# A change to a kernel

A Trainium2 kernel in raw Bass. Each change is traced through the code before it is run; then its result is given, and at the end why.

## The inputs

From the reference program:

~~~python
D_MODEL = 2048
BATCH = 1
SEQ = 256
DEPTH = 1
DEC_BATCH = 8
DEC_SEQ = 8
PAST_LEN = 1024
PAGE_SIZE = 128
HEAD_DIM = 64
ATT_HEADS = (D_MODEL // 2) // HEAD_DIM
ATT_GROUPS = ATT_HEADS // 4
ATT_HPG = ATT_HEADS // ATT_GROUPS
ATT_WIDTH = ATT_HEADS * HEAD_DIM
KV_WIDTH = ATT_GROUPS * HEAD_DIM
N_BRANCH = 3
CMP_BLOCK = 32
CMP_STRIDE = 16
CMP_RATIO = CMP_BLOCK // CMP_STRIDE
CMP_HIDDEN = 256
SEL_BLOCK = 64
N_SEL = 8
WINDOW = 512
Q_BLOCK = 128
HG_KEY = 128
HG_VAL = 128
HG_HEADS = (D_MODEL // 2) // HG_VAL
HG_WIDTH = HG_HEADS * HG_VAL
HG_CHUNK = 64
MIX_WIDTH = ATT_WIDTH + HG_WIDTH
D_FF = 256 * ((8 * D_MODEL // 3 + 255) // 256)
N_BUCKETS = 32
MAX_DISTANCE = 1024
EPS = 1e-6
IN_SPLITS = (ATT_WIDTH, 2 * N_BRANCH * KV_WIDTH, N_BRANCH * ATT_HEADS,
             HG_HEADS * HG_KEY, HG_HEADS * HG_KEY, HG_WIDTH, HG_WIDTH)
D_IN = sum(IN_SPLITS)
kernel_name = 'nsa_hgrn2_macaron_decode_step'
~~~

The reference program's inputs, by name, type and shape:

~~~text
x_prompt: float32 [1, 256, 2048]
x_sample: float32 [8, 8, 2048]
cache_cmp_kv: float32 [1, 80, 128, 2, 4, 64]
cache_slc_kv: float32 [1, 80, 128, 2, 4, 64]
state_win_kv: float32 [1, 8, 512, 2, 4, 64]
state_hgrn: float32 [1, 8, 8, 128, 128]
page_table: int32 [8, 8]
rel_bias_table: float32 [32, 16]
hgrn_lower_bound: float32 [2, 1024]
norm_ffn1: float32 [1, 2048]
w_ffn1_gate_up: float32 [1, 2048, 11264]
w_ffn1_down: float32 [1, 5632, 2048]
norm_mix: float32 [1, 2048]
w_in: float32 [1, 2048, 6704]
q_norm: float32 [1, 4, 4, 64]
k_norm: float32 [1, 3, 4, 64]
w_cmp1: float32 [1, 2, 2, 1024, 256]
b_cmp1: float32 [1, 2, 256]
w_cmp2: float32 [1, 2, 256, 64]
b_cmp2: float32 [1, 2, 64]
attn_out_norm: float32 [1, 1024]
hgrn_out_norm: float32 [1, 8, 128]
w_out: float32 [1, 2048, 2048]
norm_ffn2: float32 [1, 2048]
w_ffn2_gate_up: float32 [1, 2048, 11264]
w_ffn2_down: float32 [1, 5632, 2048]
~~~

## The kernel

This version passes the check below. Parts that the changes do not touch are left out, as marked.

~~~python
from contextlib import ExitStack
import numpy as np
import concourse.bass as bass
from concourse import mybir
F32 = mybir.dt.float32
F32R = mybir.dt.float32r
I32 = mybir.dt.int32
ALU = mybir.AluOpType
ACT = mybir.ActivationFunctionType
AX = mybir.AxisListType
P = 128
D = 2048
KT = D // P
TP, NB, TS = 256, 8, 8
T = TP + NB * TS
# ... lines 16 to 25 left out
HG = 8
# ... lines 27 to 60 left out
def build(nc, io, scr):
    ctx = ExitStack()
    with ctx:
        BASE = 16512
        KB = 1024
        def at(name, off, shape, dt=F32):
            n = 4
            for d in shape[1:]:
                n *= d
            assert off * KB + n <= 207.8 * KB, (name, off, n)
            return nc.alloc_sbuf_tensor_at(name, shape, dt, offset=BASE + -(-int(off * KB) // 32) * 32)
# ... lines 72 to 83 left out
        gain_hg = at("gain_hg", 2.28125, [P, 8])
        b1c = at("b1c", 2.3125, [P, 4])
        b2k = at("b2k", 2.34375, [P, 1])
        b2v = at("b2v", 2.375, [64, HD])
        eps_c = at("eps_c", 2.625, [P, 1])
        lowb = at("lowb", 2.65625, [P, 2, HG])
        lb_t = at("lb_t", 2.71875, [P, 6, HG])
        overlap = at("overlap", 3, [64, 17])
        dgate = at("dgate", 4.0625, [1, 4])
        table = at("table", 3.09375, [33, HEADS])
        ptab = at("ptab", 3.1875, [1, NB * NPG], I32)
        mask_s = at("mask_s", 3.5, [64, 64])
        gsel = at("gsel", 3.75, [64, 4])
        caus = at("caus", 3.8125, [64, 64])
        kcs = at("kcs", 4.125, [P, 2, NB * 64])
        vcs = at("vcs", 8.125, [64, NB, G * HD])
        xt = at("xt", 16.125, [P, KT, T])
        xh = at("xh", 36.125, [P, KT, T], F32R)
        xl = at("xl", 56.125, [P, KT, T], F32R)
        wraw = at("wraw", 76.125, [P, RAW, D])
        whi = at("whi", 108.125, [P, 2, D], F32R)
        wlo = at("wlo", 124.125, [P, 2, D], F32R)
        hh = at("hh", 140.125, [P, FG, T], F32R)
        hl = at("hl", 167.625, [P, FG, T], F32R)
        proj = at("proj", 140.125, [P, 32, T])
        sq = at("sq", 195.2, [P, 4, T])
        sg = at("sg", 195.2, [P, 2, T])
        ht = at("ht", 197.75, [P, T])
        tg = at("tg", 199.05, [P, 2, T])
        tu = at("tu", 201.6, [P, T])
        sqsum = at("sqsum", 202.95, [P, T])
        rt = at("rt", 204.25, [P, T])
        rs = at("rs", 206.5, [P, T])
        hh2 = at("hh2", 36.125, [P, FG, T], F32R)
        sg2 = at("sg2", 63.75, [P, 2, T])
        ht2 = at("ht2", 66.375, [P, T])
        tg2 = at("tg2", 67.75, [P, 2, T])
        tu2 = at("tu2", 70.375, [P, T])
        rt2 = at("rt2", 73.125, [P, T])
        rs2 = at("rs2", 74.5, [P, T])
        xh2 = at("xh2", 140.125, [P, KT, T], F32R)
        xl2 = at("xl2", 160.125, [P, KT, T], F32R)
        hl2 = at("hl2", 180.125, [P, FG, T], F32R)
        sq2 = at("sq2", 180.125, [P, 4, T])
        sqsum2 = at("sqsum2", 185.25, [P, T])
        brow = at("brow", 36.125, [HEADS, C_ALL])
        w1raw = at("w1raw", 76.125, [P, 8, 2, 256])
# ... lines 131 to 137 stand in the diff
        w1l = at("w1l", 156.125, [P, 8, 2, 256], F32R)
        chh = at("chh", 172.125, [P, 8, 520], F32R)
        chl = at("chl", 188.375, [P, 8, 520], F32R)
        w2 = at("w2", 204.75, [P, 2, 2, HD])
        onehot = at("onehot", 8.125, [33, C_ALL])
        q2 = at("q2", 4.125, [P, 2, 4, T])
        chp_ = [at(f"chp{v}", 14.125 + 2.0625 * v, [P, 8, 66]) for v in range(2)]
        hcp = at("hcp", 18.25, [P, 2, 64])
        w2p = at("w2p", 18.75, [P, 2, 2, HD])
        kq_p = [at(f"kq_p{i}", 19.75 + 0.125 * i, [P, 32]) for i in range(4)]
        gsig = at("gsig", 178.125, [48, T])
        cmpx = at("cmpx", 22.125, [P, 4, T])
        vv = at("vv", 27.125, [P, 4, T])
        vcp = at("vcp", 34.125, [16, G * HD])
        gates_p = at("gates_p", 35.125, [P, 2, 48])
        kcp = at("kcp", 35.5, [P, 2, 16])
        w1p = at("w1p", 140.125, [P, 2, 2, 8, 256])
        rows_c = at("rows_c", 172.125, [P, 3, 512])
        graw = at("graw", 4.125, [48, T])
        rows_k = at("rows_k", 99.625, [P, 2, 2, 256])
        rows_s = at("rows_s", 103.625, [NB * TS, 2, 512])
        msq = at("msq", 92.125, [P, 2, T])
        mrt = at("mrt", 94.625, [P, 2, T])
        mrs = at("mrs", 97.125, [P, 2, T])
        kk = at("kk", 196.125, [P, 4, T])
        vp = at("vp", 201.125, [P, 2, 2, 256])
        gates_s = at("gates_s", 205.625, [P, 3, NB])
        gain_q8 = at("gain_q8", 205.75, [P, 8])
        tb_ = at("tb", 14.125, [P, 2, 4, 256])
        pt = at("pt", 22.125, [P, 5, 512])
        cpb = at("cpb", 32.125, [P, 2, HEADS, 16])
        scc_ = at("scc", 35.625, [P, 2, 4, 16])
        sc_ = at("sc", 180.125, [P, 2, 4, 512])
        stat_ = at("stat", 205.125, [P, 2, 64])
        bb = at("bb", 92.125, [P, NKS])
        bbr = at("bbr", 98.4375, [P, NKS])
        ss = [at(f"ss{k}", off, [P, NKS]) for k, off in enumerate((98.4375, 180.125))]
        qb = at("qb", 104.75, [P, 2, 64])
        knb = at("knb", 105.25, [P, 2, 80])
        psm = at("psm", 105.875, [P, 80])
        pcn = at("pcn", 106.1875, [P, 64])
        pg = at("pg", 106.4375, [64, P])
        st_s = [at(f"st_s{k}", 106.9375 + 0.1875 * k, [P, 40]) for k in range(2)]
        scr17 = at("scr17", 107.3125, [P, 2, 17])
        k_win = at("k_win", 14.125, [P, 4, 256])
        k_sel = at("k_sel", 188.125, [P, NPG, 256])
        s_v = at("s_v", 18.125, [P, 12, 256])
# ... lines 185 to 207 left out
        oraw = at("oraw", 76.125, [P, 4, D // 2])
        ohi = at("ohi", 108.125, [P, 2, D // 2], F32R)
        olo = at("olo", 124.125, [P, 2, D // 2], F32R)
        block = ctx.enter_context(nc.Block())
        X = lambda a: a.rearrange("p a b -> p (a b)")
        gu = lambda f, g: dict(kind="gu", f=f, g=g, n=2 * FG, body=4, size=D, m=P)
        dn = lambda f, g: dict(kind="dn", f=f, g=g, n=2 * KT, body=8, size=HALF * P, m=P)
        phases = [ph(0, g) for g in range(GROUPS) for ph in (gu, dn)]
        phases += [dict(kind="in", n=N_IN, body=1, size=KT * 48, last=True)]
        phases += [ph(1, g) for g in range(GROUPS) for ph in (gu, dn)]
        n = ev = pairs = 0
        for k, ph in enumerate(phases):
            ph["n0"], ph["ev0"], ph["pair0"] = n, ev + 4, pairs
            n += ph["n"]
            ev += {"gu": ph["n"] // 2, "dn": ph["n"] // 2, "in": ph["n"]}[ph["kind"]]
            pairs += ph["n"] // 2 if ph["kind"] == "gu" else 0
            ph["next"] = phases[k + 1]["size"] if k + 1 < len(phases) and not ph.get("last") else 0
            ph["ev1"] = ev + 4
            ph["norm"] = 0
        FFN1, MIX_IN, FFN2 = phases[:4], phases[4], phases[5:]
        FFN1[-1]["norm"] = 1
        FIRST = dict(h=(hh, hl), sg=sg, ht=ht, tg=tg, tu=tu, rs=rs)
        SECOND = dict(h=(hh2, hl2), sg=sg2, ht=ht2, tg=tg2, tu=tu2, rs=rs2)
        for ph in phases:
            ph["b"] = SECOND if ph.get("f") else FIRST
            ph["x"] = (xh2, xl2) if ph.get("f") else (xh, xl)
        NORMS = [dict(x=(xh, xl), sq=sq0, sum=sqsum0, rt=rt0, rs=rs, gain=gain1),
                 dict(x=(xh, xl), sq=sq, sum=sqsum, rt=rt, rs=rs, gain=gain_mix),
                 dict(x=(xh2, xl2), sq=sq2, sum=sqsum2, rt=rt2, rs=rs2, gain=gain2)]
        def steps(eng, ph, do):
            iters = ph["n"] // ph["body"]
            if ph["norm"]:
                for i in range(iters):
                    do(i, i == iters - 1)
                return
            if iters > 1:
                with eng.Fori(0, iters - 1) as i:
                    do(i, False)
            do(iters - 1, True)
# ... lines 247 to 254 left out
        def load_weights(sp, ph):
            def do(i, last, first=False):
                for j in range(ph["body"]):
                    a = ph["n0"] + j
                    if first and j < 2:
                        sp.wait_ge(s["o_lo"], N_OUT - 2 + 2 * j)
                    sp.wait_ge(s["lo_ready"], a + 1 + ph["body"] * i)
                    dst = wraw[:, a % RAW, 0:ph["size"]].rearrange("p (k m) -> p k m", m=ph["m"])
                    sp.dma_start(dst, w_src(ph, i, j)).then_inc(s[f"raw{a % RAW}"], 16)
            if ph is FFN2[0]:
                do(0, False, True)
                with sp.Fori(1, ph["n"] // ph["body"] - 1) as i:
                    do(i, False)
                do(ph["n"] // ph["body"] - 1, True)
            else:
                steps(sp, ph, do)
        def split_hi(act, ph, a, i, size):
            act.wait_ge(s[f"raw{a % RAW}"], 16 * (a // RAW + 1) + 16 * (ph["body"] // RAW) * i)
            act.wait_ge(s["tile_done"], a + 1 + ph["body"] * i)
            act.activation(whi[:, a % 2, 0:size], wraw[:, a % RAW, 0:size], ACT.Copy).then_inc(s["hi_ready"], 1)
        def split_lo(dve, ph, a, i, size):
            dve.wait_ge(s["hi_ready"], a + 1 + ph["body"] * i)
            dve.tensor_tensor(wlo[:, a % 2, 0:size], wraw[:, a % RAW, 0:size], whi[:, a % 2, 0:size].bitcast(F32),
                              ALU.subtract).then_inc(s["lo_ready"], 1)
        def size_after(ph, j, last):
            return ph["next"] if last and j == ph["body"] - 1 else ph["size"]
        def act_phase(act, ph):
            def do(i, last):
                for j in range(ph["body"]):
                    a = ph["n0"] + j
                    if size := size_after(ph, j, last):
                        split_hi(act, ph, a + 1, i, size)
                    if ph["kind"] == "gu" and j % 2 == 0:
                        k = ph["pair0"] + j // 2
                        act.wait_ge(s["tg_ready"], k + 1 + 2 * i)
                        act.wait_ge(s["ev"], ph["ev0"] - 1 + j // 2 + 2 * i)
                        act.activation(ph["b"]["sg"][:, k % 2, :], ph["b"]["tg"][:, k % 2, :], ACT.Silu
                                       ).then_inc(s["sg_ready"], 1)
                    if ph["norm"] and j % 2:
                        q = j // 2
                        m = 4 * i + q
                        act.wait_ge(s["ev"], ph["ev0"] + m + 1)
                        act_split_x(act, ph["norm"], m)
                        act.wait_ge(s["nsum"], KT * ph["norm"] + m + 1)
                        act.activation(NORMS[ph["norm"]]["sq"][:, q, :], xt[:, m, :], ACT.Square).then_inc(s["nsq"], 1)
            steps(act, ph, do)
        def dve_phase(dve, ph):
            def do(i, last):
                for j in range(ph["body"]):
                    a = ph["n0"] + j
                    if size := size_after(ph, j, last):
                        split_lo(dve, ph, a + 1, i, size)
                    kind = ph["kind"]
                    b = ph["b"]
                    if kind == "gu" and j % 2 == 0:
                        k = ph["pair0"] + j // 2
                        dve.wait_ge(s["tile_done"], a + 3 + ph["body"] * i)
                        dve.tensor_tensor(b["tg"][:, k % 2, :], bank[j][:, 0:T], b["rs"][:, :], ALU.mult
                                          ).then_inc(s["tg_ready"], 1)
                    elif kind == "gu":
                        k = ph["pair0"] + j // 2
                        f = 2 * i + j // 2
                        ht_, (h_hi, h_lo) = b["ht"], b["h"]
                        dve.wait_ge(s["tile_done"], a + 3 + ph["body"] * i)
                        dve.scalar_tensor_tensor(out=b["tu"][:, :], in0=bank[j][:, 0:T], scalar=0.5, in1=b["rs"][:, :],
                                                 op0=ALU.mult, op1=ALU.mult).then_inc(s["h_step"], 1)
                        dve.wait_ge(s["sg_ready"], k + 1 + 2 * i)
                        dve.wait_ge(s["h_step"], 3 * k + 1 + 6 * i)
                        dve.tensor_tensor(ht_[:, :], b["tu"][:, :], b["sg"][:, k % 2, :], ALU.mult
                                          ).then_inc(s["h_step"], 1)
                        dve.wait_ge(s["h_step"], 3 * k + 2 + 6 * i)
                        dve.tensor_copy(h_hi[:, bass.ds(f, 1), :], ht_[:, :].unsqueeze(1)).then_inc(s["h_step"], 1)
                        dve.wait_ge(s["h_step"], 3 * k + 3 + 6 * i)
                        dve.tensor_tensor(h_lo[:, bass.ds(f, 1), :], ht_[:, :].unsqueeze(1),
                                          h_hi[:, bass.ds(f, 1), :].bitcast(F32), ALU.subtract).then_inc(s["ev"], 1)
                    elif kind == "dn" and j % 2:
                        m = 4 * i + j // 2
                        dve.wait_ge(s["tile_done"], a + 3 + ph["body"] * i)
                        dve.tensor_tensor(xt[:, bass.ds(m, 1), :], xt[:, bass.ds(m, 1), :],
                                          bank[j // 2][:, 0:T].unsqueeze(1), ALU.add).then_inc(s["ev"], 1)
                        if ph["norm"] and m:
                            dve_split_x(dve, ph["norm"], m - 1)
            dve.wait_ge(s["ev"], ph["ev0"])
            steps(dve, ph, do)
# ... lines 339 to 351 stand in the diff
                    b = bank[j // 2 if kind == "dn" else j][0:ph["m"], 0:T]
                    h, lo_ = ph["b"]["h"] if kind == "dn" else ph["x"]
# ... lines 354 to 360 stand in the diff
                            end = k == kts - 1 and w is wlo and not (kind == "dn" and j % 2 == 0)
# ... lines 362 to 369 stand in the diff
        def dve_split_x(dve, k, t):
            hi, lo = NORMS[k]["x"]
            dve.wait_ge(s["nxh"], KT * k + t + 1)
            dve.scalar_tensor_tensor(out=lo[:, t, :], in0=xt[:, t, :], scalar=NORMS[k]["gain"][:, t:t + 1],
                                     in1=hi[:, t, :].bitcast(F32), op0=ALU.mult, op1=ALU.subtract).then_inc(s["nxl"], 1)
        def act_norm(act, k):
            act.wait_ge(s["nss"], k + 1)
            act.activation(NORMS[k]["rt"][:, :], bank[6][:, 0:T], ACT.Sqrt, scale=1.0 / D, bias=eps_c[:, 0:1]
                           ).then_inc(s["nrt"], 1)
        def pe_norm(pe, k):
            pe.wait_ge(s["nsum"], KT * (k + 1) + 4)
            pe.matmul(bank[6][:, 0:T], ones[:, :], NORMS[k]["sum"][:, :], start=True, stop=True).then_inc(s["nss"], 1)
        def pool_squares(pool, k):
            if k == 1:
                pool.wait_ge(s["ev"], FFN1[-1]["ev0"])
            if k == 2:
                pool.wait_ge(s["x_lo"], KT)
            total, sq_ = NORMS[k]["sum"], NORMS[k]["sq"]
            pool.memset(total[:, :], 0.0).then_inc(s["zeroed"], 1)
            pool.wait_ge(s["zeroed"], (1, 2, 4)[k])
            for t in range(KT):
                pool.wait_ge(s["nsq"], KT * k + t + 1)
                pool.wait_ge(s["nsum"], KT * k + 4 + t)
                pool.tensor_tensor(total[:, :], total[:, :], sq_[:, t % 4, :], ALU.add).then_inc(s["nsum"], 1)
                if k == 1 and t % 4 == 3:
                    pool.dma_start(scr["x"][:, t - 3:t + 1, :], xt[:, t - 3:t + 1, :]).then_inc(s["x_out"], 16)
        def dve_norm(dve, k):
            dve.wait_ge(s["nrt"], k + 1)
            dve.reciprocal(NORMS[k]["rs"][:, :], NORMS[k]["rt"][:, :]).then_inc(s["nrs"], 1)
            dve.wait_ge(s["nrs"], k + 1)
        TOK = [(0, P), (P, P), (2 * P, NB * TS)]
        def pe_compress(pe, v, et):
            if et == 0:
                pe.wait_ge(s["w1p_ld"], 48)
                pe.wait_ge(s["chp_set"], 2 + 8 * (v + 1))
                pe.wait_ge(s["g_p"], 1)
                if v:
                    pe.wait_ge(s["c_silu"], 2 * 8 + 4)
            for r in range(2):
                for j in range(8):
                    mm = pe.matmul(bank[7][:, 64 * et:64 * et + 64], w1p[:, v, r, j, et * P:(et + 1) * P],
                                   chp_[v][:, j, r:r + 64], start=(r, j) == (0, 0), stop=(r, j) == (1, 7))
            mm.then_inc(s["c_h"], 1)
        def pe_compress_second(pe, u, v, hcv, w2v, nch):
            pe.wait_ge(s["c_silu"], 2 * u + 4)
            if v == 0:
                for par in range(2):
# ... lines 417 to 453 left out
        def dve_compress_scale(dve, k, nch, dst, kq):
# ... lines 455 to 457 left out
            for g2 in range(2):
                c = slice(g2 * nch, (g2 + 1) * nch)
                dve.scalar_tensor_tensor(out=dst(g2), in0=kq[0][:, c], scalar=gain_k[:, g2:g2 + 1], in1=kq[3][:, c],
                                         op0=ALU.mult, op1=ALU.mult).then_inc(s["c_kc"], 1)
# ... lines 462 to 473 left out
        UNITS_C = 8
# ... lines 475 to 479 left out
        def sync_cached(sp):
            def unit(u):
                v, i = u // 4, u % 4
                for k in range(16):
                    page = sp.value_load(ptab[0:1, 16 * i + k:16 * i + k + 1], min_val=0, max_val=cache_cmp.shape[0] - 1)
                    if k == 0 and u >= 2:
                        sp.wait_ge(s["c_lo"], 8 * (u - 1))
                    sp.dma_start(pages[u % 2][:, k].rearrange("p g j c -> p (g j c)"),
                                 cache_cmp[bass.ds(page, 1), v].rearrange("n p e -> (n p) e")
                                 ).then_inc(s[f"rows_ld{u % 2}"], 16)
            sp.dma_start(ptab[:, :], io["page_table"].rearrange("b n -> (b n)").unsqueeze(0)).then_inc(s["ld_pt"], 16)
            sp.wait_ge(s["ld_pt"], 16)
            for u in range(UNITS_C):
                unit(u)
                if u == 1:
                    sp.wait_ge(s["b_mm"], NB_ROWS)
                    sp.dma_start(xt[:, :, :], io["x_t"].rearrange("(k p) t -> p k t", p=P)).then_inc(s["ld_x"], 16)
                if u == 2:
                    for half in range(2):
                        sp.wait_ge(s["w1_lo"], 8)
                        sp.dma_start(*first_layer(1, half)).then_inc(s[f"w1_ld{half}"], 16)
        def act_first_layer(act, v, j):
            act.wait_ge(s[f"w1_ld{j // 4}"], 16 * v + 16)
            if v:
                act.wait_ge(s["c_j"], 8 * 3 + j + 1)
            act.activation(w1h[:, j], w1raw[:, j], ACT.Copy).then_inc(s["w1_hi"], 1)
        def dve_first_layer(dve, v, j):
            dve.wait_ge(s["w1_hi"], 8 * v + j + 1)
            dve.tensor_tensor(w1l[:, j], w1raw[:, j], w1h[:, j].bitcast(F32), ALU.subtract
                              ).then_inc(s["w1_lo"], 1)
        def page_columns(u, j):
            return pages[u % 2][:, :, :, j, :].rearrange("p n g c -> p g n c")
        def chunk_columns(a, j):
            return a[:, j, 0:512].rearrange("p (g n c) -> p g n c", g=G, n=16)
        def act_cached(act):
            for u in range(UNITS_C + 1):
                for t in x_tiles(u):
                    if t == 0:
                        act.wait_ge(s["ld_x"], 16)
                        act.wait_ge(s["b_out"], 16)
                        act.wait_ge(s["ld_small"], 16 * N_SMALL)
                    act_split_x(act, 0, t)
                    act.wait_ge(s["nsum"], t + 1)
                    act.activation(sq0[:, t % 4, :], xt[:, t, :], ACT.Square).then_inc(s["nsq"], 1)
                for j in range(8) if u < UNITS_C else ():
                    if u % 4 == 0:
                        act_first_layer(act, u // 4, j)
                    if j == 0:
                        act.wait_ge(s[f"rows_ld{u % 2}"], 256 * (u // 2) + 256)
# ... lines 529 to 538 stand in the diff
                    act.wait_ge(s["c_j"], 8 * u)
                    if u >= 2:
                        act.wait_ge(s["c_2"], u - 1)
                    for et in range(2):
# ... lines 543 to 548 stand in the diff
                    act_compress_square(act, u - 2, P, kq_s)
        def cached_bank(u):
            return 4 - 2 * (u % 2)
        def dve_cached(dve):
            for u in range(UNITS_C + 2):
                if u == 2:
                    dve.wait_ge(s["ld_small"], 16 * N_SMALL)
                for t in x_tiles(u):
                    dve_split_x(dve, 0, t)
                for j in range(8) if u < UNITS_C else ():
                    if u % 4 == 0:
                        dve_first_layer(dve, u // 4, j)
# ... lines 561 to 569 stand in the diff
                if 2 <= u < 6:
                    if u > 2:
                        dve.wait_ge(s["c_kc"], 2 * (u - 2))
# ... lines 573 to 578 stand in the diff
                if u >= 2:
                    pe.wait_ge(s["c_silu"], 2 * u)
                for j in range(8):
                    if u % 4 == 0:
                        pe.wait_ge(s["w1_lo"], 2 * u + j + 1)
                    pe.wait_ge(s["c_lo"], 8 * u + j + 1)
                    for r in range(2):
                        for et in range(2):
                            e = slice(et * P, (et + 1) * P)
                            hi, lo = chh[:, j, r:r + 512], chl[:, j, r:r + 512]
                            pe.matmul(bank[b0 + et][:, :], w1h[:, j, r, e], hi, start=(j, r) == (0, 0), stop=False)
                            pe.matmul(bank[b0 + et][:, :], w1h[:, j, r, e], lo, start=False, stop=False)
                            mm = pe.matmul(bank[b0 + et][:, :], w1l[:, j, r, e], hi, start=False, stop=(j, r) == (7, 1))
                    mm.then_inc(s["c_j"], 1)
                if u == UNITS_C - 1:
                    pe_norm(pe, 0)
                if u == 1:
                    pe.wait_ge(s["ld_small"], 16 * N_SMALL)
                if u:
                    pe_cached_second(pe, u - 1)
                if 2 <= u < 6:
                    if u > 2:
                        pe.wait_ge(s["c_rt"], u - 2)
                    pe_compress_norm(pe, u - 2, P, kq_s)
            pe_cached_second(pe, UNITS_C - 1)
        def pe_cached_second(pe, u):
            if 0 < u < 4:
                pe.wait_ge(s["c_kr"], u)
            if u > 4:
                pe.wait_ge(s["c_vc"], 2 * (u - 4))
            pe_compress_second(pe, u, u // 4, hc, w2, P)
        cache_cmp = io["cache_cmp"]
        slc_k, slc_v = io["slc_k"], io["slc_v"]
        IN0, EV0 = MIX_IN["n0"], MIX_IN["ev0"]
        EV_IN = EV0 + N_IN
        A_CMP, A_K, A_V, A_Q, A_H = 1, 5, 9, 13, 21
        NORMED = list(range(A_K, A_V)) + list(range(A_Q, A_H))
        def evicted(a):
            return EV0 + a + 1
        def in_tile(a):
            if a == 0:
                return graw[:, :]
            if a < A_K:
                return cmpx[:, a - A_CMP, :]
            if a < A_V:
                return kk[:, a - A_K, :]
            if a < A_Q:
# ... lines 626 to 631 left out
        def in_hi(act, a):
# ... lines 633 to 635 left out
            act.activation(whi[:, g % 2, 0:size], wraw[:, a % 2, 0:size], ACT.Copy).then_inc(s["hi_ready"], 1)
        def in_lo(dve, a):
            g, size = IN0 + a, KT * in_width(a)
            dve.wait_ge(s["hi_ready"], g + 1)
            dve.tensor_tensor(wlo[:, g % 2, 0:size], wraw[:, a % 2, 0:size], whi[:, g % 2, 0:size].bitcast(F32),
                              ALU.subtract).then_inc(s["lo_ready"], 1)
        def in_matmuls(pe, a, half):
            g, m = IN0 + a, in_width(a)
            if half == 0:
                pe.wait_ge(s["hi_ready"], g + 1)
                pe.wait_ge(s["ev"], evicted(a - 2) if a >= 2 else EV0)
            o = bank[a % 2][0:m, 0:T]
            products = [(w, x, k) for w, x in ((whi, xh), (whi, xl), (wlo, xh)) for k in range(KT)]
            for w, x, k in products[24 * half:24 * half + 24]:
                if a == 0 and w is whi:
                    pe.wait_ge(s["nxh" if x is xh else "nxl"], KT + k + 1)
                if w is wlo and k == 0:
                    pe.wait_ge(s["lo_ready"], g + 5)
                c = slice(k * m, (k + 1) * m)
                mm = pe.matmul(o, w[:, g % 2, c], x[:, k, :], start=w is whi and x is xh and k == 0,
                               stop=w is wlo and k == KT - 1)
            if half:
                mm.then_inc(s["tile_done"], 1)
        def in_evict(dve, a):
# ... lines 660 to 665 left out
            dve.tensor_tensor(in_tile(a), bank[a % 2][0:m, 0:T], rs[0:m, :], ALU.mult).then_inc(s["ev"], 1)
        def sum_bank(x):
            return bank[(2 if x < 4 else 6) + x % 2][:, 0:T]
        def act_square(act, x):
            act.wait_ge(s["ev"], evicted(NORMED[x]))
# ... lines 671 to 703 left out
        def pe_rows(pe, idx):
            t0, nt = TOK[idx % 3]
            if idx < 3:
                pe.wait_ge(s["ev"], evicted(A_K - 1))
            else:
                pe.wait_ge(s["m_ap"], 2 if idx < 6 else 4)
                pe.wait_ge(s["ev"], evicted(A_V + 1 if idx < 6 else A_V + 3))
# ... lines 711 to 715 left out
        def evict_rows(eng, idx, copy):
# ... lines 717 to 722 left out
            elif i == 2:
# ... lines 724 to 738 left out
        def pe_in(pe):
            pe.sem_inc(s["s_pv"], 1)
            pe.sem_inc(s["s_sc"], 1)
            for a in range(N_IN):
                if a == 1:
                    pe_norm(pe, 1)
# ... lines 745 to 771 left out
        def act_in(act):
            for a in range(N_IN):
                if a + 1 < N_IN:
                    in_hi(act, a + 1)
                if a == 1:
                    act_norm(act, 1)
                    act.wait_ge(s["ev"], evicted(0))
# ... lines 779 to 822 left out
        def dve_in(dve, link):
            dve.sem_inc(s["s_add"], 1)
            dve.sem_inc(s["s_o"], 1)
            for a in range(N_IN + 1):
                if a == 1:
                    link(dve.tensor_scalar(gain_q8[:, :], gain_q[:, :], HD ** -0.5, None, ALU.mult))
                    dve_norm(dve, 1)
# ... lines 830 to 856 left out
        def pool_in(pool):
# ... lines 858 to 861 left out
            for v in range(2):
                pool.wait_ge(s["ev"], evicted(A_CMP + 2 * v + 1))
# ... lines 864 to 898 left out
        def sync_in(sp):
            for a in range(N_IN):
# ... lines 901 to 903 left out
                if a == 5:
                    sp.wait_ge(s["ev"], EV0)
# ... lines 906 to 1008 left out
        def buf(a, n):
            return a[:, (n + 1) % 2] if a is sc_ else a[:, n % 2]
# ... lines 1011 to 1056 left out
        def pe_att(pe, hs):
            for n, step in att_steps(hs):
                if (n, step) == (0, 0):
                    pe.wait_ge(s["c_kc"], 10)
# ... lines 1061 to 1405 left out
        CH, SUB = 64, 16
# ... lines 1407 to 1454 left out
        def pe_values_turned(pe, hs):
            for idx in turned_values(hs):
                (t0, nt), quad = TOK[idx // 2], idx % 2
                if idx == 0:
                    pe.wait_ge(s["s_add"], 5 * NB + 1)
                    pe.wait_ge(s["ev"], evicted(A_H + T_HI + HG - 1))
# ... lines 1461 to 1527 left out
        def pe_out(pe, i):
# ... lines 1529 to 1531 left out
            for w, xs in ((ohi, xh), (ohi, xl), (olo, xh)):
                if w is olo:
                    pe.wait_ge(s["o_lo"], i + 1)
                for k in range(8):
                    x = 8 * (i // KT) + k
                    if i % KT == 0 and w is ohi:
                        pe.wait_ge(s["x_hi" if xs is xh else "x_lo"], x + 1)
                    c = slice(k * P, (k + 1) * P)
                    mm = pe.matmul(bank[i % 2][:, 0:T], w[:, i % 2, c], xs[:, x, :], start=w is ohi and xs is xh and k == 0,
                                   stop=w is olo and k == 7)
# ... lines 1542 to 1603 left out
        def dve_decays(dve, c):
# ... lines 1605 to 1608 left out
            if c < NC:
                last = hb[:, :, CH * c + CH - 1].unsqueeze(2).to_broadcast([P, HG, CH])
# ... lines 1611 to 1617 left out
                dve.tensor_tensor(ks_[:, c % 2], last, hb[:, :, tk], ALU.subtract).then_inc(s["h_sub"], 1)
            else:
                mid = hb[:, :, TP + TS // 2 - 1:T:TS].unsqueeze(3).to_broadcast([P, HG, NB, TS])
                last = hb[:, :, TP + TS - 1:T:TS].unsqueeze(3).to_broadcast([P, HG, NB, TS])
                dve.tensor_tensor(by_seq(dq_[:, c % 2]), by_seq(hb[:, :, tk]), mid, ALU.subtract)
                dve.tensor_tensor(by_seq(keys_of(c, 0)), mid, by_seq(hb[:, :, tk]), ALU.subtract).then_inc(s["h_sub"], 1)
                dve.tensor_tensor(by_seq(ks_[:, c % 2]), last, by_seq(hb[:, :, tk]), ALU.subtract).then_inc(s["h_sub"], 1)
# ... lines 1625 to 1741 left out
        def mix_pe(pe):
            pe_in(pe)
            pe.wait_ge(s["ev"], EV_IN)
# ... lines 1745 to 1748 left out
            for b in range(BEATS):
                if b < 2 * (NC + 1):
                    if b % 2 == 0:
                        pe_hgrn_scores(pe, b // 2)
                    elif b // 2 < NC:
                        pe_hgrn_results(pe, b // 2)
                elif b - 10 < HG:
# ... lines 1756 to 1762 left out
        def mix_act(act):
# ... lines 1764 to 1772 left out
            for b in range(BEATS + 1):
                if b in OUT_AT:
                    act_out(act, OUT_AT[b] + 1)
                if b < 2 * (NC + 1):
# ... lines 1777 to 1780 left out
                    elif b // 2 < NC:
# ... lines 1782 to 1799 left out
        def act_next_x(act, m):
            act.wait_ge(s["o_ev"], KT + m + 1)
            act_split_x(act, 2, m)
            act.wait_ge(s["nsum"], 2 * KT + m + 1)
            act.activation(sq2[:, m % 4, :], xt[:, m, :], ACT.Square).then_inc(s["nsq"], 1)
        def mix_dve(dve):
# ... lines 1806 to 1815 left out
            for b in range(BEATS + 1):
# ... lines 1817 to 1826 left out
                if b < 2 * (NC + 1):
                    if b % 2 == 0:
                        dve_masked(dve, b // 2)
                    elif b // 2 < NC:
# ... lines 1831 to 1850 left out
        def mix_sync_end(sp):
            for m0, m1 in ((0, 8), (8, 12), (12, 14), (14, 15), (15, 16)):
                sp.wait_ge(s["ev"], phases[-1]["ev0"] + m1)
# ... lines 1854 to 1856 left out
        def _(sp):
            sync_cached(sp)
            sp.wait_ge(s["w1_lo"], 16)
            sp.wait_ge(s["c_lo"], 8 * (UNITS_C - 1))
            for k, ph in enumerate(FFN1):
                load_weights(sp, ph)
                if k == 0:
                    sp.wait_ge(s["c_kc"], 8)
# ... lines 1865 to 1869 left out
            for ph in FFN2:
# ... lines 1871 to 1873 left out
        def _(act):
# ... lines 1875 to 1881 left out
            for ph in FFN1:
# ... lines 1883 to 1886 left out
            split_hi(act, FFN2[0], FFN2[0]["n0"], 0, D)
            act_next_x(act, KT - 1)
            act_norm(act, 2)
            for ph in FFN2:
                act_phase(act, ph)
        @block.gpsimd
        def _(pool):
# ... lines 1894 to 1918 left out
            pool.dma_start(scr["bias"], brow[:, :]).then_inc(s["b_out"], 16)
            pool.sem_inc(s["nsum"], 4)
            pool_squares(pool, 0)
            for b in range(NB):
                pool.dma_start(io["o_win_sample"][0, b, 0:512 - TS].rearrange("t v g d -> t (v g d)"),
                               io["state_win_kv"][0, b, TS:512].rearrange("t v g d -> t (v g d)")
                               ).then_inc(s["kv_out"], 16)
            pool_squares(pool, 1)
            mix_pool(pool)
            pool_squares(pool, 2)
        @block.vector
        def _(dve):
            dve.sem_inc(s["lo_ready"], 4)
            dve.sem_inc(s["ev"], 4)
            dve.wait_ge(s["consts"], 3)
            for k in range(NB_ROWS):
                nk = min(512, C_ALL - 512 * k)
                dve.wait_ge(s["b_mm"], k + 1)
                dve.tensor_copy(brow[:, 512 * k:512 * k + nk], bank[k % 4][0:HEADS, 0:nk]).then_inc(s["b_row"], 1)
            for a in (chh, chl):
                dve.memset(a[:, :, 512:520].bitcast(F32), 0.0).then_inc(s["ch_pad"], 1)
            dve_cached(dve)
            for ph in FFN1:
                dve_phase(dve, ph)
            dve.wait_ge(s["ev"], MIX_IN["ev0"])
            mix_dve(dve)
            for k in range(2, SLOTS):
                dve.wait_ge(s[f"sn_out{k}"], 16 * (HG // SLOTS))
            split_lo(dve, FFN2[0], FFN2[0]["n0"], 0, D)
            dve_norm(dve, 2)
            for ph in FFN2:
                dve_phase(dve, ph)
        @block.tensor
        def _(pe):
            pe.sem_inc(s["tile_done"], 2)
            pe.wait_ge(s["ld_table"], 32)
            pe.wait_ge(s["consts"], 3)
            for k in range(NB_ROWS):
                nk = min(512, C_ALL - 512 * k)
                if k >= 4:
                    pe.wait_ge(s["b_row"], k - 3)
                pe.matmul(bank[k % 4][0:HEADS, 0:nk], table[:, :], onehot[:, 512 * k:512 * k + nk], start=True, stop=True
                          ).then_inc(s["b_mm"], 1)
            pe.wait_ge(s["b_row"], NB_ROWS)
            pe.wait_ge(s["ch_pad"], 2)
            pe_cached(pe)
            pe.wait_ge(s["nxl"], KT)
# ... lines 1966 to 1973 stand in the diff
        'rel_bias_table', 'hgrn_lower_bound', 'norm_ffn1', 'w_ffn1_gate_up', 'w_ffn1_down', 'norm_mix',
        'k_norm', 'w_cmp1', 'b_cmp1', 'w_cmp2', 'b_cmp2', 'hgrn_out_norm',
        'norm_ffn2', 'w_ffn2_gate_up', 'w_ffn2_down']
_OUTS = [('o_y', (D, T)), ('o_cmp_prompt', (1, 1, TP, 2, G, HD)),
         ('o_slc_prompt', (1, 1, TP, 2, G, HD)), ('o_win_prompt', (1, 1, TP, 2, G, HD)),
         ('o_hgrn_prompt', (1, 1, HG, P, P)), ('o_cmp_sample', (1, NB, TS, 2, G, HD)),
         ('o_slc_sample', (1, NB, TS, 2, G, HD)), ('o_win_sample', (1, NB, 512, 2, G, HD)),
         ('o_hgrn_sample', (1, NB, HG, P, P))]
def _constants():
    import math
    def bucket(dist):
        n = np.maximum(dist, 0)
        logn = np.log(np.maximum(n, 1).astype(np.float32) / np.float32(16))
        large = 16 + (logn / np.float32(math.log(64)) * np.float32(16)).astype(np.int32)
        return np.where(n < 16, n, np.minimum(large, 31))
    full = np.arange(LF) - 127
    win = np.arange(LW) - 7
    cs = (PAST + np.arange(TS)[:, None] - (16 * np.arange(64)[None] + 31)).ravel()
    cp = (np.arange(TP)[:, None] - (16 * np.arange(16)[None] + 31)).ravel()
    dist = np.concatenate([full, win, cs, cp])
    seen = np.concatenate([full >= 0, (win >= 0) & (win < 512),
                           np.tile(np.arange(64) < 63, TS), (cp >= 0) & np.tile(np.arange(16) < 15, TP)])
    onehot = np.zeros((33, C_ALL), np.float32)
    onehot[np.where(seen, bucket(dist), 32), np.arange(C_ALL)] = 1.0
    r = np.arange(P)
    same = ((r[:, None] // 32 == r[None] // 32) & (r[:, None] % TS == r[None] % TS)).astype(np.float32)
    pair = (r[:, None] // 64 == r[None] // 64).astype(np.float32)
    c = np.arange(64)
    causal = (c[:, None] <= c[None]).astype(np.float32)
    mask = causal * (c[:, None] // TS == c[None] // TS)
    seq = (c[:, None] // TS % 4 == np.arange(4)[None]).astype(np.float32)
    cst, bst = 16 * np.arange(64)[:, None], 64 * np.arange(17)[None]
    ov = np.clip(np.minimum(cst + 32, bst + 64) - np.maximum(cst, bst), 0, None) / 32
    ov[63] = 0
    return {"c_ident": np.eye(P, dtype=np.float32), "c_same": same, "c_pair": pair, "c_mask": mask.astype(np.float32),
            "c_seq": seq, "c_causal": causal, "c_overlap": ov.astype(np.float32), "c_onehot": onehot}
def _layouts(inputs):
    x = np.concatenate([np.asarray(inputs[n]).reshape(-1, D) for n in ("x_prompt", "x_sample")])
    c = np.asarray(inputs["cache_cmp_kv"])[0].reshape(-1, 8, 8, 2, 2, G, HD)
    slc = np.asarray(inputs["cache_slc_kv"])[0]
    win = np.asarray(inputs["state_win_kv"])[0].reshape(NB, 4, P, 2, G, HD)
    def turned(k):
        return k.reshape(-1, P, 2, 2, HD).transpose(0, 3, 4, 2, 1).reshape(-1, P, 256)
    def paired(a):
        rest = a.shape[1:]
        return np.moveaxis(a.reshape(2, 2, 4, HD, *rest), 1, 2).reshape(-1, *rest)
# ... lines 2020 to 2025 left out
    kv = w_kv.reshape(D, 3, 2, G * HD)
# ... lines 2027 to 2029 left out
    mixer = [("w_mix", tiles(w_mix, P)), ("w_gate", tiles(w_gate, 48)[0]),
             ("w_mix_out", np.ascontiguousarray(tiles(np.concatenate([paired(w_out[:HEADS * HD]), w_out[HEADS * HD:]]), P)
                                                .reshape(KT, P, 2, D // 2).transpose(2, 0, 1, 3).reshape(2 * KT, P, D // 2))),
# ... lines 2033 to 2041 left out
def kernel(**inputs):
# ... lines 2043 to 2060 left out
    return (y[:TP].reshape(1, TP, D), y[TP:].reshape(NB, TS, D)) + tuple(r.results[0][name] for name, _ in _OUTS[1:])
~~~

## The check

Each version is built for the chip and then run in the instruction-level simulator with its race detector on. The run must end, and the outputs must be finite and agree with the reference within bounds. A version can fail by a data race, a semaphore race, a deadlock, NaN or inf, wrong values, a read of memory that it has not written, or a refusal by the build. The simulator fills memory that was never written with NaN and refuses most reads of bytes that still belong to an earlier tile. The race detector takes semaphore waits and drains, with what follows from them, as order. Queue order serves between TensorE's matmuls and transposes, except in the row-tile case below; on another engine it does not order a compute instruction's write after an earlier compute instruction's read, whatever the distance. It also counts as data races, when nothing orders them, two engines on one PSUM bank and 32-partition quadrant, reads included; two matmuls from different row tiles of one tiling mode into one bank and quadrant; and two Pool instructions in which different Q7 cores both read or both write the same 16 partitions, the cores being counted from each operand's start partition. A wait on an engine's compute instruction covers its earlier compute instructions. Most reads of SBUF or PSUM bytes last written under another tensor's name are refused, padding included.

## Change 1, to the kernel above

~~~diff
--- before.py
+++ after.py
@@ -131,7 +131,7 @@
         pages = [at(f"pages{k}", 92.125 + 16 * k, [P, 16, G, 8, 8]) for k in range(2)]
         sq0 = at("sq0", 124.125, [P, 4, T])
         sqsum0 = at("sqsum0", 129.25, [P, T])
-        rt0 = at("rt0", 130.5, [P, T])
+        rt0 = at("rt0", 138.125, [P, T])
         hc = at("hc", 132.125, [P, 2, 512])
         kq_s = [at(f"kq_s{k}", 136.125 + k, [P, 256]) for k in range(4)]
         w1h = at("w1h", 140.125, [P, 8, 2, 256], F32R)
@@ -339,13 +339,15 @@
             if ph["norm"]:
                 dve_split_x(dve, ph["norm"], KT - 1)
         def pe_phase(pe, ph):
-            def do(i, last):
+            def do(i, last, first_x=False):
                 for j in range(ph["body"]):
                     a = ph["n0"] + j
                     kind = ph["kind"]
                     pe.wait_ge(s["hi_ready"], a + 1 + ph["body"] * i)
                     if kind == "gu":
                         pe.wait_ge(s["ev"], ph["ev0"] - 1 + j // 2 + 2 * i)
+                    elif j == 1:
+                        pe.wait_ge(s["ev"], ph["ev0"] + 4 * i)
                     else:
                         pe.wait_ge(s["ev"], ph["ev0"] - 3 + j // 2 + 4 * i)
                     kts = HALF if kind == "dn" else KT
@@ -354,7 +356,11 @@
                     for w, x in ((whi, h), (whi, lo_), (wlo, h)):
                         if w is wlo:
                             pe.wait_ge(s["lo_ready"], a + 5 + ph["body"] * i)
+                        if first_x and j == 0 and w is whi and x is lo_:
+                            pe_norm(pe, 2)
                         for k in range(kts):
+                            if first_x and j == 0 and w is whi:
+                                pe.wait_ge(s["nxh" if x is h else "nxl"], 2 * KT + k + 1)
                             c = slice(k * ph["m"], (k + 1) * ph["m"])
                             kk = k + HALF * (j % 2) if kind == "dn" else k
                             first = k == 0 and w is whi and x is h and not (kind == "dn" and j % 2)
@@ -362,8 +368,14 @@
                             mm = pe.matmul(b, w[:, a % 2, c], x[:, kk, :], start=first, stop=end)
                     mm.then_inc(s["tile_done"], 1)
             if ph["kind"] == "dn":
-                pe.wait_ge(s["ev"], ph["ev0"])
-            steps(pe, ph, do)
+                pe.wait_ge(s["ev"], ph["ev0"] - 1)
+            if ph is FFN2[0]:
+                do(0, False, True)
+                with pe.Fori(1, ph["n"] // ph["body"] - 1) as i:
+                    do(i, False)
+                do(ph["n"] // ph["body"] - 1, True)
+            else:
+                steps(pe, ph, do)
         def act_split_x(act, k, t):
             hi, lo = NORMS[k]["x"]
             act.activation(hi[:, t, :], xt[:, t, :], ACT.Copy, scale=NORMS[k]["gain"][:, t:t + 1]).then_inc(s["nxh"], 1)
@@ -529,10 +541,6 @@
                     if u:
                         act.wait_ge(s["c_j"], 8 * (u - 1) + j + 1)
                     act.activation(chunk_columns(chh, j), page_columns(u, j), ACT.Copy).then_inc(s["c_hi"], 1)
-                if u == UNITS_C - 1:
-                    act_norm(act, 0)
-                    act.wait_ge(s["c_lo"], 8 * UNITS_C)
-                    split_hi(act, FFN1[0], 0, 0, D)
                 if u == 1:
                     act.wait_ge(s["ld_small"], 16 * N_SMALL)
                 if u:
@@ -543,6 +551,12 @@
                         act.activation(hc[:, et, :], bank[cached_bank(u - 1) + et][:, :], ACT.Silu,
                                        bias=b1c[:, 2 * ((u - 1) // 4) + et:2 * ((u - 1) // 4) + et + 1]
                                        ).then_inc(s["c_silu"], 1)
+                if u == UNITS_C - 1:
+                    act.wait_ge(s["c_lo"], 8 * UNITS_C)
+                    split_hi(act, FFN1[0], 0, 0, D)
+                if u == UNITS_C:
+                    act.wait_ge(s["c_kc"], 8)
+                    act_norm(act, 0)
                 if 3 <= u < 7:
                     act_compress_root(act, u - 3, P, kq_s)
                 if 2 <= u < 6:
@@ -561,9 +575,6 @@
                     dve.wait_ge(s["c_hi"], 8 * u + j + 1)
                     dve.tensor_tensor(chunk_columns(chl, j), page_columns(u, j), chunk_columns(chh, j).bitcast(F32),
                                       ALU.subtract).then_inc(s["c_lo"], 1)
-                if u == UNITS_C - 1:
-                    dve_norm(dve, 0)
-                    split_lo(dve, FFN1[0], 0, 0, D)
                 if 3 <= u < 7:
                     c = slice((u - 3) * P, (u - 2) * P)
                     dve_compress_scale(dve, u - 3, P, lambda g2: kcs[:, g2, c], kq_s)
@@ -573,6 +584,11 @@
                     dve_compress_bias(dve, u - 2, P, kq_s)
                 elif u >= 6:
                     dve_compress_values(dve, u - 2, P, u - 6)
+                if u == UNITS_C - 1:
+                    dve.wait_ge(s["nss"], 1)
+                    split_lo(dve, FFN1[0], 0, 0, D)
+                if u == UNITS_C + 1:
+                    dve_norm(dve, 0)
         def pe_cached(pe):
             for u in range(UNITS_C):
                 b0 = cached_bank(u)
@@ -1966,8 +1982,6 @@
             for ph in FFN1:
                 pe_phase(pe, ph)
             mix_pe(pe)
-            pe_norm(pe, 2)
-            pe.wait_ge(s["nxl"], 3 * KT)
             for ph in FFN2:
                 pe_phase(pe, ph)
 _INS = ['state_win_kv', 'state_hgrn', 'page_table',
~~~

### Trace

**Step 1. Hunks in order.**
- `rt0` moves from 130.5 to 138.125.
- `pe_phase`: `do` gains `first_x`. Down tiles with j == 1 wait on `ev` for `ev0 + 4*i`.
- With `first_x`, `pe_norm(pe, 2)` and waits on `nxh`/`nxl` sit inside tile 0. This touches banks 0 and 6.
- The down phase starts at `ev0 - 1`, and FFN2[0] gets a peeled loop.
- `act_cached`: `split_hi` of tile 0 now follows the Silu at u = 7. `act_norm(0)` moves to u = 8, behind `c_kc >= 8`.
- `dve_cached`: `split_lo` of tile 0 moves to the end of u = 7, behind `nss >= 1`. `dve_norm(0)` moves to u = 9.
- PE block: `pe_norm(pe, 2)` and the `nxl >= 3 * KT` wait are removed.

**Step 2. Bytes of `rt0`.** T = 320, so `rt0` is 1.25 KiB, at 138.125 to 139.375. The `kq_s` buffers are 1 KiB each from 136.125, so it covers `kq_s[2]` and part of `kq_s[3]`. It also lies in `wlo` slot 1 (132.125 to 140.125). Are the `kq_s` accesses over before `act_norm(0)` writes? Scale increments `c_kc` twice a unit, for units 0 to 3 at DVE u = 3 to 6, and `dve.wait_ge(s["c_kc"], 2 * (u - 2))` fits a count from zero. Eight therefore means the last scale has read `kq[3]`, with the earlier DVE instructions covered. The Activation writes to `kq_s` (square, root) are on the same queue and feed that scale. The new `act.wait_ge(s["c_kc"], 8)` closes it.

**Step 3. `wlo` slot 0.** It spans 124.125 to 132.125 and holds `sq0` and `sqsum0` (ending at 130.5). `hc` begins at 132.125 and is not touched. `split_lo` now runs before `dve_norm`, so who still reads the two buffers? `pe_norm(0)` reads `sqsum0` and increments `nss`. It waited for `nsum` 20, which is the last Pool add, the last reader of `sq0`. `dve.wait_ge(s["nss"], 1)` orders all of it.

**Step 4. `wlo` slot 1.** `split_lo` of tile 1 comes in `dve_phase`, after `dve_norm(0)`. That waits on `nrs`, so the read of `rt0` is complete, and so are the older DVE reads of `kq_s`. `hc` is last read by PE's second layer of unit 7, whose result the DVE consumes at u = 9 in `dve_compress_values`, before `dve_norm`. Its inner wait is left out, but the data dependence requires one.

**Step 5. `whi` slot 0 over `pages[1]`.** The range 108.125 to 116.125 is read by Activation and DVE through unit 7. `act.wait_ge(s["c_lo"], 8 * UNITS_C)` moved together with `split_hi`. Covered.

**Step 6. Does bank 6 survive until the later `act_norm(0)`?** PE now runs `pe_cached_second` for units 6 and 7 before Activation reads bank 6, and the output bank is in left-out lines. In the passing version, DVE at u = 7 ran `dve_norm(0)`, hence after `pe_norm(0)`, and only then evicted unit 5, whose second layer PE had finished at u = 6. So unit 5's values were live while `pe_norm` wrote bank 6. The wait `c_vc >= 2 * (u - 4)` makes every value unit wait for the one before, which indicates a single buffer. The value output is therefore not in bank 6. FFN1 uses banks 0 to 3. The lines themselves are unseen, so some risk is left.

**Step 7. Can the cached tail deadlock?**
- Activation u = 7: `c_j` 56, `c_2` 6, Silu of unit 6, `c_lo` 64, then `raw0`. Sync loads `raw0` after `c_lo` 56.
- DVE u = 7: 64 `c_lo`, values of unit 5, `nss` 1 from PE after its u = 7 matmuls, then `hi_ready` 1.
- PE: second(6) needs Silu 6 and `c_vc` 4, both issued before any block.
- DVE u = 8: values of unit 6. Activation u = 8: `c_2` 7, Silu 7, `c_kc` 8, `nss` 1, `nrt`.
- PE second(7) needs `c_vc` 6 and Silu 7. DVE u = 9: values 7, then `nrt`.

No cycle. `rs` is read first by DVE in FFN1, after the `nrs` wait.

**Step 8. Down phase at `ev0 - 1`.** FG = 22 and HALF = 11. Tile j = 0 reads h tiles 0 to 10; 21 finished pairs cover those. It writes bank 0, last read for pair 20, which is also finished. Pair 21 lives in banks 2 and 3. Tile j = 1 reads h 11 to 21; its wait at i = 0 is `ev0`, all 22 pairs. Later j ≥ 2 tiles follow it on the queue.

**Step 9. The j = 1 wait for larger i.** At i = 1 it is `ev0 + 4`: m = 0 to 3 evicted. The bank need was only `ev0 + 1`, so it is stricter. DVE's eviction of m = 3 needs its own tile and the hi/lo split of the next tile. That split needs only an earlier `tile_done`. At i = 3 it is `ev0 + 12`, by the same argument. In the norm phase the Activation wait is on that same eviction, followed by Pool sums, none depending on PE's next tile. Progress holds.

**Step 10. FFN2 tile 0.** `x is h` selects `nxh >= 33 + k`, and `lo_` selects `nxl >= 33 + k`; both counters stand at 32 after two norms. The `wlo` pass reads xh2 tiles already waited for. `pe_norm(2)` opens and closes in bank 6 while bank 0's group is open. The Trainium skill's PSUM page confines the `first_mm` clear to one bank, so bank 0's sum is kept.

**Step 11. Is bank 0 free without the old `nxl` wait?** `pe_out(30)` used bank 0, and its eviction is the 31st `o_ev`. Only `act_next_x(act, KT - 1)` follows `split_hi` in the Activation block; the call for tile 14 must come before, since `nxh` counts in tile order. It waits for `o_ev` 31. PE's `hi_ready >= a + 1` therefore covers that eviction. Bank 1 is written at tile 1, after `nxh` 48, which needs `o_ev` 32.

**Step 12. Progress and overwrites there.** `nsum` 52 needs `act_next_x(15)`, which follows `split_hi` and depends on no FFN2 tile. `lo_ready` at a + 5 comes from the DVE `split_lo` before `dve_norm(2)`. `hl2` overlays `sqsum2`, but DVE writes it only after `tile_done` of tile 0, behind the norm matmul. The loop is 0, Fori 1 to 9, 10: eleven trips, each run once.

**Step 13. Weighing.** No fault was found. The riskiest new access is `act_norm(0)` writing `rt0` over `kq_s`, closed by `act.wait_ge(s["c_kc"], 8)`. Next is PE's early write to bank 0, closed through `hi_ready`. The residual doubt is bank 6 under the unseen second-layer lines. The forecast is a pass.

Verdict before the run: it passes the check (chance of passing: 84 in 100).

### Result

The version passed the check. It also gave the right result on a Trainium2 chip.

## Why change 1 passed

A near version failed with a data race:

~~~text
RaceCondition: Single-core race (core 0)
READ(sqsum0_109) without proper synchronization with prior op WRITE(wlo_80) which is DVE instruction #132, but this READ is only synchronized with DVE instructions through #129.
Prior Instruction I-7334 : DVE TensorTensor wait:S[s_hi_ready]>=1 out=[dt.float32r@wlo_80_set:[[4096, 128], [1, 2048]]] in=[dt.float32@wraw_78_set:[[8192, 128], [1, 2048]], dt.float32@whi_79_set:[[4096, 128], [1, 2048]]] op=AluOpType.subtract  update:S[s_lo_ready]++1
[cut]
~~~

From that version to this one:

~~~diff
--- before.py
+++ after.py
@@ -132,5 +132,5 @@
         sq0 = at("sq0", 124.125, [P, 4, T])
         sqsum0 = at("sqsum0", 129.25, [P, T])
-        rt0 = at("rt0", 130.5, [P, T])
+        rt0 = at("rt0", 138.125, [P, T])
         hc = at("hc", 132.125, [P, 2, 512])
         kq_s = [at(f"kq_s{k}", 136.125 + k, [P, 256]) for k in range(4)]
@@ -556,4 +556,5 @@
                     split_hi(act, FFN1[0], 0, 0, D)
                 if u == UNITS_C:
+                    act.wait_ge(s["c_kc"], 8)
                     act_norm(act, 0)
                 if 3 <= u < 7:
@@ -585,5 +586,5 @@
                     dve_compress_values(dve, u - 2, P, u - 6)
                 if u == UNITS_C - 1:
-                    dve.wait_ge(s["nsum"], KT + 4)
+                    dve.wait_ge(s["nss"], 1)
                     split_lo(dve, FFN1[0], 0, 0, D)
                 if u == UNITS_C + 1:
~~~

`split_lo(dve, FFN1[0], 0, 0, D)` now runs before `dve_norm(dve, 0)`. It writes `wlo` slot 0, 8 KiB from 124.125 to 132.125, which covers `sqsum0` at 129.25 to 130.5. The last reader of `sqsum0` is the matmul in `pe_norm(pe, 0)`.

The near version guarded the write with `dve.wait_ge(s["nsum"], KT + 4)`. That count (20) is the one `pe_norm` itself waits for, so it covers Pool's adds and leaves the DVE write and the PE read free to overlap. The message names this pair: READ(`sqsum0_109`) against the write of `wlo_80`, I-7334. In this version `dve.wait_ge(s["nss"], 1)` waits for the increment on the matmul that reads the sum. The rule, a wait on the last reader and not on the producer, follows from the code and the message.

`rt0` at 130.5 also lay in that slot, and no printed wait orders the write by `act_norm` against `split_lo`: by the code, either one could overwrite the other's data before it is read. The message does not name this; it was not run alone. At 138.125 `rt0` lies over `kq_s[2]` and `kq_s[3]` and in `wlo` slot 1. `act.wait_ge(s["c_kc"], 8)` closes the first, and the second is written only after `dve_norm` waits on `nrs`.

The chip run also gave the right result.

The trace in hindsight. The forecast was right. Step 3 decided it: it names `pe_norm(0)` as reader of `sqsum0` and closes it with `nss`, the line the near version lacked. Step 2 closes the moved `rt0` by `c_kc` 8 (two a unit, four units). One sentence of step 6 claims too much: the wait on `c_2` puts `pe_cached_second` of unit 6 before `act_norm(0)`, but no printed wait puts that of unit 7 before it, so that one may run beside or after the read of bank 6. The conclusion of step 6 does not depend on this.

Some rest on left-out lines: step 4 (the wait inside `dve_compress_values`), step 6 (the bank of the second-layer output, inferred from the old order and the `c_vc` wait) and step 11 (the place of `act_next_x` for tile 14). For the simulator and its race detector the pass settles the doubt on bank 6 and the early write of bank 0; the unseen lines themselves stay unread. Step 13 ranks `rt0` first, while the near failure was on `sqsum0`.

To carry over. When a write into overlaid SBUF is moved earlier, list every buffer inside its byte range and order the write after each one's last reader, by semaphore waits or drains or what follows from them (here `nss` also covers Pool's reads of `sq0`); a wait on the count that the reader also waits for does not order the two. Check too whether a buffer in the range is written later.
